# A change to a kernel

A Trainium2 kernel in Tile. Each change is traced through the code before it is run; then its result is given, and at the end why.

## The inputs

From the reference program:

~~~python
D_MODEL = 1024
BATCH = 1
SEQ = 1024
DEPTH = 1
PLE_DIM = 256
ATTN_HEADS = 8
ATTN_KV_HEADS = 2
ATTN_HEAD_DIM = 64
ATTN_GROUPS = ATTN_HEADS // ATTN_KV_HEADS
WINDOW = 128
ATTN_BLOCK = 128
ROPE_THETA = 10000.0
DN_HEADS = 4
DN_HEAD_DIM = 128
DN_CONV = 4
DN_CHUNK = 64
D_FF = 4 * D_MODEL
EPS = 1e-6
ATTN_Q = ATTN_HEADS * ATTN_HEAD_DIM
ATTN_KV = ATTN_KV_HEADS * ATTN_HEAD_DIM
DN_W = DN_HEADS * DN_HEAD_DIM
MIX_WIDTH = ATTN_Q + DN_W
SPLIT_SIZES = (ATTN_Q, ATTN_KV, ATTN_KV, DN_W, DN_W, DN_W, DN_W, DN_HEADS, DN_HEADS)
D_IN = sum(SPLIT_SIZES)
CONV_CH = 3 * DN_W
kernel_name = "hybrid_swa_sink_gated_deltanet_block"
_drawn_inputs = setup_inputs
def setup_inputs(seed: int = 0) -> dict:
    key = jax.random.key(seed)
    ks = jax.random.split(key, 20)
    f32 = jnp.float32
    nrm = lambda k, shape, s: jax.random.normal(k, shape, f32) * s
    gain = lambda k, shape: 1.0 + 0.02 * jax.random.normal(k, shape, f32)
    dt = jnp.exp(jax.random.uniform(ks[6], (DEPTH, DN_HEADS), f32, np.log(1e-3), np.log(1e-1)))
    return {
        "x": nrm(ks[0], (BATCH, SEQ, D_MODEL), 1.0),
        "p": nrm(ks[1], (DEPTH, BATCH, SEQ, PLE_DIM), 1.0),
        "norm_mix": gain(ks[2], (DEPTH, D_MODEL)),
        "w_in": nrm(ks[3], (DEPTH, D_MODEL, D_IN), D_MODEL ** -0.5),
        "conv_w": nrm(ks[4], (DEPTH, DN_CONV, CONV_CH), DN_CONV ** -0.5),
        "a_log": jnp.log(jax.random.uniform(ks[5], (DEPTH, DN_HEADS), f32, 1.0, 16.0)),
        "dt_bias": dt + jnp.log(-jnp.expm1(-dt)),
        "dn_norm": gain(ks[7], (DEPTH, DN_HEAD_DIM)),
        "sinks": nrm(ks[8], (DEPTH, ATTN_HEADS), 0.5),
        "w_o": nrm(ks[9], (DEPTH, MIX_WIDTH, D_MODEL), MIX_WIDTH ** -0.5),
        "norm_mlp": gain(ks[10], (DEPTH, D_MODEL)),
        "w_up": nrm(ks[11], (DEPTH, D_MODEL, D_FF), D_MODEL ** -0.5),
        "w_down": nrm(ks[12], (DEPTH, D_FF, D_MODEL), D_FF ** -0.5),
        "norm_ple": gain(ks[13], (DEPTH, D_MODEL)),
        "w_ple_gate": nrm(ks[14], (DEPTH, D_MODEL, D_MODEL), D_MODEL ** -0.5),
        "w_ple_proj": nrm(ks[15], (DEPTH, PLE_DIM, D_MODEL), PLE_DIM ** -0.5),
        "norm_final": gain(ks[16], (D_MODEL,)),
    }
def setup_inputs(seed=0):
    import zlib
    import numpy as np
    out = dict(_drawn_inputs(seed))
    spreads = {}
    factors = {'norm_mix': 4.063,
     'dn_norm': 6.792,
     'sinks': 200.0,
     'norm_mlp': 11.824,
     'norm_ple': 200.0,
     'norm_final': 23.547,
     'p': 8.0,
     'w_ple_gate': 8.0,
     'w_ple_proj': 8.0}
    for name, (base, spread) in spreads.items():
        noise = np.random.default_rng([zlib.crc32(name.encode()), seed]).standard_normal(out[name].shape)
        drawn = base * np.exp(spread * noise) if base else spread * noise
        out[name] = __import__('jax').numpy.asarray(drawn.astype(out[name].dtype))
    for name, factor in factors.items():
        out[name] = (out[name] * factor).astype(out[name].dtype)
    return out
~~~

## The kernel

This version passes the check below. Parts that the changes do not touch are left out, as marked.

~~~python
from contextlib import ExitStack
import numpy as np
import concourse.bass as bass
import concourse.tile as tile
from concourse import bacc, mybir
from concourse.bass_utils import run_bass_kernel_spmd
from concourse._compat import with_exitstack
F32 = mybir.dt.float32
F32R = mybir.dt.float32r
AF = mybir.ActivationFunctionType
ALU = mybir.AluOpType
AX = mybir.AxisListType
PSUM = bass.MemoryType.PSUM
DRAM = bass.MemoryType.DRAM
P = 128
D = 1024
S = 1024
NT = 8
KT = 8
HB = 512
FF = 4096
EPS = 1e-6
NEG = -1.0e30
CQ, CKV, CDQ, CDK, CDV, CDZ = 0, 512, 776, 1288, 1800, 2312
NKV = 264
WN = 2 * NKV
K_ID, K_LE, K_OFF, K_SEL, K_GT, K_END = 0, 128, 256, 320, 384, 512
class Event:
    done = False
class Banks:
    def __init__(self, n):
        self.n = n
    @property
    def done(self):
        return self.n > 0
class Flow:
    def __init__(self):
        self.now, self.tasks, self.filler, self.hold = 0.0, [], None, None
    def add(self, *gens):
        self.tasks += [[g, self.now] for g in gens]
    def step(self):
        for x in self.tasks:
            w = x[1]
            if w.done if isinstance(w, (Event, Banks)) else w <= self.now:
                try:
                    w = next(x[0])
                    x[1] = w if isinstance(w, (Event, Banks)) else self.now + w
                except StopIteration:
                    self.tasks.remove(x)
                return
        if self.filler and (self.hold is None or self.hold.done):
            try:
                self.hold = next(self.filler)
            except StopIteration:
                self.filler = None
            return
        self.now = min(x[1] for x in self.tasks if not isinstance(x[1], (Event, Banks)))
    def run(self, *events):
        while not all(e.done for e in events) if events else self.tasks:
            self.step()
class Pe:
    def __init__(self, tc, flow):
        self.tc, self.flow = tc, flow
    def matmul(self, o, lh, rh, **k):
        n = int(np.prod(rh.shape[1:]))
        us = 4 * n / 2400 * lh.shape[-1] / P if lh.dtype == F32 else max(n, 256) / 2400
        self.tc.nc.tensor.matmul(o, lh, rh, **k)
        self.flow.now += us
    def transpose(self, o, x, i):
        self.tc.nc.tensor.transpose(o, x, i)
        self.flow.now += 0.11
def bc(ap, dim, n):
    a = ap.unsqueeze(dim)
    shape = list(a.shape)
    shape[dim] = n
    return a.to_broadcast(shape)
@with_exitstack
def hybrid_block(ctx, tc, t, out):
    nc = tc.nc
    V, A, G, SY = nc.vector, nc.scalar, nc.gpsimd, nc.sync
    flow = Flow()
    T = Pe(tc, flow)
    cnt = [0]
    def nm(s):
        cnt[0] += 1
        return f"{s}{cnt[0]}"
    def pool(name, bufs=1, **k):
        return ctx.enter_context(tc.tile_pool(name=name, bufs=bufs, **k))
    cp = pool("cp")
    wraw = pool("wraw", bufs=2)
    wsp = pool("wsp", bufs=4)
    keep = pool("keep")
    cvp = pool("cvp", bufs=2)
    dram = pool("dram", space=DRAM)
    ps = {}
    def bank(p):
        return p.tile([P, 512], F32, tag="b", name=nm("bk"))
    ring = {}
    def psum(ctx, **bufs):
        for k, n in bufs.items():
            ring[k] = Banks(n)
            ps[k] = ctx.enter_context(tc.tile_pool(name=nm(f"ps{k}"), bufs=n, space=PSUM))
    psum(ctx, g=3)
    def banks(names):
        return [bank(ps[i]) for i in names]
    def take(k):
        live = ring[k]
        while live.n == 0:
            yield live
        live.n -= 1
        b = bank(ps[k])
        def free():
            live.n += 1
        return b, free
    def ctile(shape, name, dt=F32):
        return cp.tile(shape, dt, tag=name, name=name)
    R1 = keep.tile([P, 8192], F32R, tag="R1", name="R1")
    H = keep.tile([P, 6180], F32, tag="H", name="H")
    def part(tag, dt=F32):
        return keep.tile([P, 2048], dt, tag=tag, name=nm(tag))
    AT = [part("AT0"), part("AT1")]
    Z = part("Z")
# ... lines 123 to 128 left out
    mhalf = ctile([P, 16], "mhalf")
    A.activation(mhalf, ones[:, 0:16], AF.Copy, scale=-0.5)
    gmix = ctile([P, KT], "gmix")
    A.dma_start(gmix, t["norm_mix"])
    gmlp, gple = ctile([P, KT], "gmlp"), ctile([P, KT], "gple")
    cw = ctile([P, 12, 4], "cw")
    G.dma_start(cw, t["conv_w"])
# ... lines 136 to 139 left out
    mgt = cvp.tile([P, HB], F32, tag="cv", name="mgt")[:, :P]
    G.dma_start(mgt, t["con"][:, K_GT:])
    G.dma_start(gmlp, t["norm_mlp"])
    G.dma_start(gple, t["norm_ple"])
    nea = rows[:, 0:4]
    dtb = rows[:, 4:8]
    sinkB = rows[:, 8:16]
    normw = rows[:, 16:144]
    nsink = ctile([P, 8], "nsink")
    V.tensor_scalar(nsink, sinkB, -1.0, None, op0=ALU.mult)
    ba = ctile([P, NT, 8], "ba")
    rstd = ctile([P, NT], "rstd")
    halo = ctile([P, 12, 3], "halo")
    V.memset(halo, 0.0)
    XD = [dram.tile([64, 1024], F32, tag=f"XD{i}", name=f"XD{i}") for i in range(2)]
    def split(hi, lo, src, lo_eng):
        A.copy(hi, src)
        lo_eng.tensor_tensor(lo, src, hi.bitcast(F32), op=ALU.subtract)
    def wunit(src, n=512, lo_eng=None, sp=None, raw=None):
        if raw is None:
            raw = wraw.tile([P, WN], F32, tag="raw", name=nm("raw"))
        SY.dma_start(raw[:, :n], src)
        w = (sp or wsp).tile([P, 2, 512 if sp else WN], F32R, tag="w", name=nm("w"))
        split(w[:, 0, :n], w[:, 1, :n], raw[:, :n], lo_eng or G)
        return w[:, :, :n]
    PASSES = ((0, 0), (0, 1), (1, 0))
    def mm3(o, lh, rh, first, last):
        for i, (a, b) in enumerate(PASSES):
            T.matmul(o, lh(a), rh(b), start=first and i == 0, stop=last and i == 2)
    def mm3h(o, lh, rh, first, last):
        for i, (a, b) in enumerate(PASSES):
            for x in range(2):
                cs = slice(x * 256, x * 256 + 256)
                T.matmul(o[:, cs], lh(a), rh(b)[:, cs], start=first and i == 0 and x == 0,
                         stop=last and i == 2 and x == 1)
    def uview(u, b, kt):
        o = (b * KT + kt) * HB
        return u[:, o:o + HB]
    def gemm_a(c0, u, evac, names, n=512, lo_eng=None, step=None, done=None, after=None, raws=None):
        bs = []
        for k in names:
            bs.append((yield from take(k)))
        for kt in range(KT):
            if step:
                step(kt)
            if 2 * n > WN:
                w, o = wunit(t["w_in"][kt * P:(kt + 1) * P, c0:c0 + n], n, lo_eng, raw=raws and raws(kt)), 0
            elif kt % 2 == 0:
                w, o = wunit2(t["w_in"], kt // 2, c0, lo_eng, n), 0
            else:
                o = n
            for m in range(4):
                mm3(bs[m][0][:, :n], lambda a: uview(u, a, kt)[:, m * P:(m + 1) * P],
                    lambda b: w[:, b, o:o + n], kt == 0, kt == KT - 1)
                yield
        if done:
# ... lines 196 to 198 left out
        for m in range(4):
            evac(m, bs[m][0])
            bs[m][1]()
    def ahead(mark):
        return tc.high_priority(tc.cur_priority - mark)
    def wunit2(src, k2, c0, lo_eng=None, n=256):
        raw = wraw.tile([P, WN], F32, tag="raw", name=nm("raw"))[:, :2 * n]
        SY.dma_start(raw.rearrange("p (k n) -> p k n", k=2),
                     src.rearrange("(k p) n -> p k n", p=P)[:, k2 * 2:k2 * 2 + 2, c0:c0 + n])
        w = wsp.tile([P, 2, WN], F32R, tag="w", name=nm("w"))[:, :, :2 * n]
        split(w[:, 0], w[:, 1], raw, lo_eng or G)
        return w
    def gemm_b2(c0, u, evac, lo_eng=None, mm=None):
        for g in range(2):
            f = []
            bs = []
            for _ in range(2):
                b, free = yield from take("g")
                bs.append(b)
                f.append(free)
            for kt in range(KT):
                if kt % 2 == 0:
                    w = wunit2(t["w_in"], kt // 2, c0 + g * 256, lo_eng)
                for m in range(2):
                    o = kt % 2 * 256 + m * P
                    (mm or mm3)(bs[m], lambda a: w[:, a, o:o + P], lambda b: uview(u, b, kt),
                         kt == 0, kt == KT - 1)
                    if kt < KT - 1 or m == 0:
                        yield
            evac(g, bs)
            f[0]()
            f[1]()
            yield
    def gemm_a2(src, c0, u, evac, lo_eng=None, step=None, done=None):
        for g in range(2):
            f = []
            bs = []
            for _ in range(2):
                b, free = yield from take("g")
                bs.append(b)
                f.append(free)
            for kt in range(KT):
                if step and g == 0:
                    step(kt)
                    done.done = kt == KT - 1
                if kt % 2 == 0:
                    w = wunit2(src, kt // 2, c0 + g * 256, lo_eng)
                o = kt % 2 * 256
                for m in range(4):
                    for i, (a, b) in enumerate(PASSES):
                        T.matmul(bs[m // 2][:, m % 2 * 256:m % 2 * 256 + 256],
                                 uview(u, a, kt)[:, m * P:(m + 1) * P], w[:, b, o:o + 256],
                                 start=kt == 0 and i == 0 and m % 2 == 0,
                                 stop=kt == KT - 1 and i == 2 and m % 2 == 1)
                    if m % 2 and (kt < KT - 1 or m == 1):
                        yield
            for m in range(4):
# ... lines 256 to 258 left out
            yield
    rsb = [None, ctile([P, HB], "rsb")]
    def slot(n):
        return AT[n // 4][:, n % 4 * HB:(n % 4 + 1) * HB]
    def u_step(hb, u, eng):
        def step(kt):
            acc = rsb[hb]
            xr = slot(4 * hb + kt % (4 if hb else 8)) if kt else acc
            SY.dma_start(xr, t["xT"][kt * P:(kt + 1) * P, hb * HB:(hb + 1) * HB])
            g = gmix[:, kt:kt + 1]
            A.activation(uview(u, 0, kt), xr, AF.Copy, scale=g)
            V.scalar_tensor_tensor(uview(u, 1, kt), xr, g, uview(u, 0, kt).bitcast(F32),
                                   op0=ALU.mult, op1=ALU.subtract)
            A.activation(xr, xr, AF.Square)
            if kt:
                eng.tensor_tensor(acc, acc, xr, op=ALU.add)
        return step
    def u_rstd(hb, xp):
        acc = rsb[hb]
        b, free = yield from take("e")
        for tt in range(4):
            T.matmul(b[:, tt:tt + 1], acc[:, tt * P:(tt + 1) * P], ones[:, 0:1],
                     start=True, stop=True)
        ms = xp.tile([P, 4], F32, tag="ms", name=nm("ms"), bufs=2)
        V.tensor_scalar(ms, b[:, 0:4], 1.0 / D, EPS, op0=ALU.mult, op1=ALU.add)
        r = rstd[:, hb * 4:hb * 4 + 4]
        G.tensor_tensor(r, ms, mhalf[:, 0:4], op=ALU.pow)
        free()
    def row_bc(r, dg=None):
        rh = cp.tile([P, 2, 4], F32R, tag="rh", name=nm("rh"))
        split(rh[:, 0], rh[:, 1], r, V)
        if dg is None:
            dg = wsp.tile([P, 2, WN], F32R, tag="w", name=nm("dg"))[:, :, :HB]
        for i in range(2):
            V.tensor_tensor(dg[:, i].rearrange("p (t s) -> p t s", t=4), bc(ident, 1, 4),
                            bc(rh[:, i].bitcast(F32), 2, P), op=ALU.mult)
        return dg
    def rows_rstd(hb):
        dg = row_bc(rstd[:, hb * 4:hb * 4 + 4])
        yield 4.75
        b, free = yield from take("e")
        for i in range(2):
            T.matmul(b, onesR, dg[:, i], start=i == 0, stop=i == 1)
        A.copy(rsb[hb], b)
        free()
    def rs(tt):
        return rstd[:, tt:tt + 1]
    def conv_evac(kind, hb, dst, cvp):
        def evac(g, bs):
# ... lines 308 to 313 left out
            for m in (2 * g, 2 * g + 1):
                x, j = dst[:, m], kind * 4 + m
                cv = cvp.tile([P, HB], F32, tag="cv", name=nm("cv"))
# ... lines 317 to 323 left out
    def h4(ap):
        return ap.rearrange("p (h s) -> p h s", h=4)
    XW = 4 * (HB + 3)
# ... lines 327 to 329 left out
    def z_evac(hb):
        def evac(m, g, b):
            V.tensor_scalar(zs[:, m, g * 256:g * 256 + 256], b, rs(hb * 4 + m), None, op0=ALU.mult)
            if m == 3 and g:
                z_gate(zs)
        return evac
    def z_gate(zz):
        A.activation(zz, zz, AF.Silu)
        for i in range(4):
            z = zz[:, i].rearrange("p (h d) -> p h d", h=4)
            G.tensor_tensor(z, z, bc(normw, 1, 4), op=ALU.mult)
    px = ExitStack()
    dn = px.enter_context(tc.tile_pool(name="dn", bufs=1))
    up0 = tc.tile_pool(name="up0", bufs=1)
    U0 = up0.__enter__().tile([P, 8192], F32R, tag="U0", name="U0")
# ... lines 345 to 347 left out
    atx = tc.tile_pool(name="atp", bufs=1, side="right")
    atp = atx.__enter__()
    tab = atp.tile([P, 2, NT, 32], F32, tag="tab", name="tab")
    G.dma_start(tab, t["rope"])
    amask = atp.tile([P, 256], F32, tag="amask", name="amask")
    G.dma_start(amask, t["amask"])
    rsb[0] = atp.tile([P, HB], F32, tag="rsb", name="rsb0")
    vA = atp.tile([P, NT, P], F32, tag="vA", name="vA")
    kH = atp.tile([P, 2, 5, P], F32R, tag="kH", name="kH")
    kL = atp.tile([P, 2, 5, P], F32R, tag="kL", name="kL")
# ... lines 358 to 360 left out
    def kv_evac(hb):
        def evac(m, b):
            tt = hb * 4 + m
            kraw[tt] = scr[:, 1024 + m * P:1024 + (m + 1) * P]
            A.activation(kraw[tt], b[:, 0:P], AF.Copy, scale=rs(tt))
            A.activation(vA[:, tt], b[:, P:2 * P], AF.Copy, scale=rs(tt))
            A.activation(ba[:, tt], b[:, 2 * P:NKV], AF.Copy, scale=rs(tt))
        return evac
    def aq_evac(hb):
        def evac(m, g, b):
            tt = hb * 4 + m
            A.copy(slot(tt)[:, g if isinstance(g, slice) else slice(g * 256, g * 256 + 256)], b)
        return evac
    def rope(x, n, tt, eng, dup=None):
        o = 0 if n == 8 else 1536
        ra, rb = (scr[:, o + i * n * 64:o + (i + 1) * n * 64].rearrange("p (h e d) -> p h e d", h=n, e=2)
# ... lines 377 to 391 left out
    def key_prep(tt):
        kr = kraw.pop(tt)
        k2 = scr[:, 1792:2048]
        rope(kr, 2, tt, G, k2)
        yield 3.96
        b, free = yield from take("e")
        b2 = b[:, 0:2 * P].rearrange("p (v s) -> p v s", v=2)
        for kv in range(2):
            T.transpose(b2[:, kv], k2[:, kv * P:(kv + 1) * P], ident)
        for j in (tt % 4 + 1, 0) if tt == 3 else (tt % 4 + 1,):
            split(kH[:, :, j], kL[:, :, j], b2, V)
        free()
    def q_rope(tt):
        rope(slot(tt), 8, tt, G)
    def att_q(n):
# ... lines 407 to 410 left out
        qT = atp.tile([P, 2, 4, P], F32R, tag="qT", name=nm("qT"), bufs=1)
# ... lines 412 to 419 left out
    def att_scores(n, gp, kv, qT):
        lo = 0 if n else P
        h0 = kv * 4 + gp * 2
        st = lambda x: atp.tile([P, 2], F32, tag=x, name=nm(x), bufs=4)
        b, free = yield from take("d")
        mx, sm = st("mx"), st("sm")
        s = atp.tile([P, 2, 257], F32, tag="s", name=nm("s"), bufs=3)
# ... lines 427 to 445 left out
    def att_pt(n, kv, s):
        b, free = yield from take("d")
        b = b.rearrange("p (k g s) -> p k g s", k=2, g=2)
        kbs = slice(0 if n else 1, 2)
        for kb in range(kbs.start, 2):
            for i in range(2):
                T.transpose(b[:, kb, i], s[:, i, kb * P:(kb + 1) * P], ident)
        pt = atp.tile([P, 2, 2, P], F32, tag="pt", name=nm("pt"), bufs=2)
        (A.copy if kv else V.tensor_copy)(pt[:, kbs], b[:, kbs])
        free()
        return pt
    def att_pv(n, gp, pts, b):
        kbs = (0, 1) if n else (1,)
        for kb in kbs:
            for kv in range(2):
                T.matmul(b[kv * 64:kv * 64 + 64, gp * 256:gp * 256 + 256],
                         vA[:, n - 1 + kb, kv * 64:kv * 64 + 64],
                         pts[kv][:, kb].rearrange("p g s -> p (g s)"),
                         start=kb == kbs[0], stop=kb == kbs[-1])
        if gp:
            A.copy(slot(n), b)
# ... lines 467 to 494 left out
    def dt_(shape, name, p=dn, bufs=None, dt=F32):
        return p.tile(shape, dt, tag=name, name=nm(name), bufs=bufs)
# ... lines 497 to 500 left out
    def scalars(s, hb):
# ... lines 502 to 506 left out
        V.tensor_scalar(beta, beta, 1.0, None, op0=ALU.add)
# ... lines 508 to 511 left out
        V.tensor_tensor(e_, e_, a_, op=ALU.min)
        V.tensor_scalar(a_, a_, 0.0, None, op0=ALU.max)
        A.activation(e_, e_, AF.Exp)
        V.tensor_scalar(f_, e_, 2.0, None, op0=ALU.add)
        V.reciprocal(f_, f_)
        V.tensor_tensor(e_, e_, f_, op=ALU.mult)
        V.tensor_tensor(f_, e_, e_, op=ALU.mult)
# ... lines 519 to 521 left out
        V.scalar_tensor_tensor(g_, g_, 1.0, e_, op0=ALU.add, op1=ALU.mult)
        V.scalar_tensor_tensor(g_, g_, 2.0, a_, op0=ALU.mult, op1=ALU.add)
        V.tensor_tensor(v44(g_), v44(g_), bc(nea, 1, 4), op=ALU.mult)
# ... lines 525 to 527 left out
        V.tensor_tensor(gl, g_, gh.bitcast(F32), op=ALU.subtract)
# ... lines 529 to 537 left out
        s["LD"] = dram.tile([64, 1024], F32, tag="LD", name=nm("LD"), bufs=2)
        s["XD"] = XD[hb]
        s["BD"] = dram.tile([16, P], F32, tag="BD", name=nm("BD"), bufs=2)
    def norms(s, q, k):
        b, free = yield from take("e")
        sq = dt_([P, 2, 4, P], "rD", bufs=1, dt=F32R).bitcast(F32).rearrange("p i h c -> p i (h c)")
# ... lines 544 to 557 left out
        for tt in range(4):
# ... lines 559 to 579 left out
        G.tensor_tensor(rk, ssk, mhalf, op=ALU.pow)
# ... lines 581 to 586 left out
        G.tensor_tensor(cc, ssq, mhalf, op=ALU.pow)
# ... lines 588 to 590 left out
        def decay(tt):
            rD = dt_([P, 2, 4, P], "rD", bufs=1, dt=F32R)
            for i, g in enumerate(("gh", "gl")):
                G.tensor_tensor(rD[:, i], bc(mle, 1, 4),
                                bc(s[g][:, tt * 4:tt * 4 + 4].bitcast(F32), 2, P), op=ALU.mult)
            return rD
        rD = decay(0)
        yield 3.3
        for tt in range(4):
# ... lines 600 to 629 left out
    def inverse(s, g):
        if g:
            LS = dt_([P, 2, 4, P], "rD", bufs=1, dt=F32R).bitcast(F32).rearrange("p i h c -> p (i h c)")
            XS = dt_([P, 4, P], "et", bufs=1).rearrange("p h c -> p (h c)")[:, 0:256]
        else:
            LS, XS = dt_([P, 1024], "LS", bufs=1), dt_([P, 256], "XS", bufs=1)
# ... lines 636 to 650 left out
    def merge(s, tt):
        KE, X = s["KE"][tt], Xt[tt % 2]
# ... lines 653 to 656 left out
        w = lambda name, one=0: dt_([P, 4, 64], name if one else f"{name}{tt % 2}", du, bufs=1)
        def mm4(o, lh, rh):
            for h in range(4):
                for r in rr:
                    T.matmul(o[r, h], lh(r, h), rh(r, h), start=True, stop=True)
        XT, bo = w("XT"), w("bo", 1)
        X, XT = XT, X
        V.transpose(fl(X), fl(XT))
        G.tensor_tensor(bo, bc(offL, 1, 4), bc(bbt, 2, 64), op=ALU.mult)
# ... lines 666 to 668 left out
        Y = w("Y", 1)
        V.tensor_tensor(Y, b0, bo, op=ALU.mult)
        yield 1.15
        lo, up = rr
# ... lines 673 to 683 left out
        V.tensor_tensor(X4[lo], X[lo], b2[lo], op=ALU.subtract)
# ... lines 685 to 687 left out
        V.tensor_tensor(X4[up], b3[up], bc(bbt, 2, 64)[up], op=ALU.mult)
# ... lines 689 to 694 left out
    def load_x(s, tt):
        X = Xt[tt % 2]
        xd = s["XD"].rearrange("(t h b) (j i) -> t b j h i", t=4, h=4, j=32)
        for blk in range(4):
            c0 = (blk % 2) * 32
            SY.dma_start(X[blk * 32:blk * 32 + 32, :, c0:c0 + 32], xd[tt, blk])
    def prep(s, hb, tt, grp, q, k, v, res):
        sl = slice(3 + tt * P, 3 + (tt + 1) * P)
        TT = s["KE"][tt][:, grp * 2:grp * 2 + 2]
# ... lines 704 to 732 left out
        W = None
        if hb + tt:
            W = dt_([P, 2, P], "W", du, bufs=3)
# ... lines 736 to 741 left out
        for tt in range(4):
# ... lines 743 to 817 left out
        def merges():
            yield start
            load_x(s, 0)
            load_x(s, 1)
            yield 2.7
            for tt in range(4):
                yield from merge(s, tt)
                merged[tt].done = True
        def preps():
            for n in range(8):
                if (hb, n // 2) not in DIRECT:
                    yield merged[n // 2]
                if n > 2:
                    yield used[n - 3]
                yield from prep(s, hb, n // 2, n % 2, q, k, v, res)
                ready[n].done = True
            prepped.done = hb == 1
        return [scan(s, hb, g, q, k, res, ready, merged, used, gate) for g in range(2)] + [preps(), merges()]
    def mix_split(hb, g0):
        a = dn0 if g0 else h4(AT[hb]).rearrange("p t (g s) -> p t g s", g=4)
        for g in range(4):
            hi, lo = (uview(R1, i, g0 + g).rearrange("p (t s) -> p t s", t=4) for i in range(2))
            split(hi, lo, a[:, :, g], G)
    def z1_evac(m, g, b):
        V.tensor_scalar(z1[0][:, m, g * 256:g * 256 + 256], b, rs(4 + m), None, op0=ALU.mult)
        if m == 3 and g:
            z_gate(z1[0])
    def hT(hb, j, n=1):
        x, o = (H, XW + j * HB) if hb == 0 else (H, j * HB) if j < 4 else (AT[1], (j - 4) * HB)
        return x[:, o:o + n * HB]
    def w_out(hb):
# ... lines 849 to 851 left out
        def rhs(b, kt):
            return dn1[b][:, kt - 4] if hb and kt > 3 else uview(R1, b, kt)
        def steps(g, bs, ks):
            for kt in ks:
                if kt % 2 == 0:
# ... lines 857 to 869 left out
        held = []
# ... lines 871 to 893 left out
    def projections():
        yield from gemm_a(CQ, U0, lambda m, b: aq_evac(0)(m, slice(None), b), "gggd", lo_eng=V,
                          step=u_step(0, U0, G), done=x_done[0],
                          raws=lambda kt: H[:, kt * 512:kt * 512 + 512])
        yield from gemm_a(CKV, U0, kv_evac(0), "gggd", n=NKV, lo_eng=V,
                          after=rstd_done[0])
        kv_done[0].done = True
        yield from gemm_b2(CDK, U0, conv_evac(1, 0, k0, cvp), V, mm3)
        yield from gemm_a2(t["w_in"], CQ, U1, aq_evac(1), lo_eng=G, step=u_step(1, U1, G),
                           done=x_done[1])
        yield rope_done[0]
        yield from gemm_a(CKV, U1, kv_evac(1), "gggd", n=NKV, lo_eng=V,
                          after=rstd_done[1])
        kv_done[1].done = True
        yield from gemm_b2(CDQ, U0, conv_evac(0, 0, q0, cvp), V, mm3)
        dk_done[0].done = True
        yield from gemm_b2(CDV, U0, conv_evac(2, 0, v0, cvp), V, mm3h)
        yield rope_done[1]
        yield from gemm_a2(t["w_in"], CDZ, U0, z_evac(0), G)
        up0.__exit__(None, None, None)
        dl = px.enter_context(tc.tile_pool(name="dl", bufs=1))
        k1, q1, v1 = X1 = [dt_([P, 4, HB + 3], f"x{i}1", dl) for i in "kqv"]
        x1.extend(X1)
        z_done[0].done = True
        yield from gemm_b2(CDK, U1, conv_evac(1, 1, k1, cvp), G, mm3h)
        yield from gemm_b2(CDQ, U1, conv_evac(0, 1, q1, cvp), G, mm3h)
        dk_done[1].done = True
        yield from gemm_b2(CDV, U1, conv_evac(2, 1, v1, cvp), V, mm3h)
        yield opened
        yield from gemm_a2(t["w_in"], CDZ, U1, z1_evac, G)
# ... lines 924 to 926 left out
        mix_split(0, 4)
        dn1.extend(h4(part(x, F32R)) for x in ("AT0", "Z"))
        mixed.done = True
        yield from w_out(0)
        mix_split(1, 0)
        yield from w_out(1)
    b = bank(ps["e"])
    for _ in range(9):
        nc.tensor.matmul(b[:, 0:P], ones, ones, start=True, stop=True)
    DIRECT = {(0, 1), (0, 2), (0, 3), (1, 0), (1, 1)}
# ... lines 937 to 939 left out
    def prepare(hb):
        yield x_done[hb]
        if hb == 0:
            A.copy(mgtR, mgt)
            A.activation(nea, nea, AF.Exp)
            V.tensor_scalar(nea, nea, -1.0, None, op0=ALU.mult)
        yield 2.68
        yield from u_rstd(hb, atp)
        h = slice(hb * 4, hb * 4 + 4)
        V.tensor_scalar(r8[:, h], rstd[:, h], 0.125, None, op0=ALU.mult)
        rstd_done[hb].done = True
# ... lines 951 to 953 left out
        for tt in range(hb * 4, hb * 4 + 4):
# ... lines 955 to 961 left out
    def attend():
        for hb in range(2):
            yield rope_done[hb]
            yield from attention(range(hb * 4, hb * 4 + 4))
            att_done[hb].done = True
    def chain(hb, qk, place):
        s = s01[hb]
        yield kv_done[hb]
        if hb:
            yield inv_done[0]
        yield from scalars(s, hb)
        yield dk_done[hb]
        q, k = qk()
        yield 5.5
        yield from norms(s, q, k)
        yield from pre(s, q, k, place)
        inv_done[hb].done = True
    flow.filler = projections()
    flow.add(prepare(0), chain(0, lambda: (q0, k0), lambda tt: (dn, ())), prepare(1), attend())
    flow.run(z_done[0], att_done[0], att_done[1], inv_done[0])
    atx.__exit__(None, None, None)
    psx.close()
    psum(psx, d=2, e=3)
    dx = px.enter_context(tc.tile_pool(name="dx", bufs=1, side="right"))
    du = px.enter_context(tc.tile_pool(name="du", bufs=2, side="right"))
    St = dt_([P, 4, P], "St", du, bufs=1)
    Xt = [dt_([P, 4, 64], f"Xt{i}", du, bufs=1) for i in range(2)]
    for x in Xt:
        G.memset(x, 0.0)
    z1.append(dt_([P, 4, HB], "z1", dx))
    opened.done = True
    def half(hb, *a):
        left = pairs(s01[hb], hb, *a)
        n = [len(left)]
        def counted(g):
            yield from g
            n[0] -= 1
            pairs_done[hb].done = n[0] == 0
        return [counted(g) for g in left]
    place1 = lambda tt: (dx, ()) if tt < 2 else (dn, (used[0][tt * 2 - 4], used[0][tt * 2 - 3]))
    left = half(0, q0, k0, v0, inv_done[0], z_done[0], used[0])
    flow.add(left[3], left[1], chain(1, lambda: (x1[1], x1[0]), place1), left[0], left[2])
    flow.run(pairs_done[0], dk_done[1])
    k1, q1, v1 = x1
    left = half(1, q1, k1, v1, inv_done[1], mixed, used[1])
    flow.add(left[1], left[0], left[3], left[2])
    flow.run()
    px.close()
    px = ExitStack()
    mt0p = px.enter_context(tc.tile_pool(name="mt0p", bufs=1))
    atp2 = px.enter_context(tc.tile_pool(name="atp2", bufs=1))
    wdn = px.enter_context(tc.tile_pool(name="wdn", bufs=6))
    M = [mt0p.tile([P, 8192], F32R, tag="M0", name="M0"), R1]
    aT = atp2.tile([P, 2, 4, S], F32R, tag="aT", name="aT")
    rB = [rsb[1]]
    FIRST = (4, 5, 0, 1, 2, 3, 6, 7)
    def norm_M(hb):
        for j in FIRST:
            h, g = hT(hb, j), gmlp[:, j:j + 1]
            A.activation(uview(M[hb], 0, j), h, AF.Copy, scale=g)
            V.scalar_tensor_tensor(uview(M[hb], 1, j), h, g, uview(M[hb], 0, j).bitcast(F32),
                                   op0=ALU.mult, op1=ALU.subtract)
    def rows_M(hb):
        for j in range(KT):
            x = cvp.tile([P, HB], F32, tag="cv", name=nm("sq")) if j else rB[hb]
            A.activation(x, hT(hb, j), AF.Square)
            if j:
                V.tensor_tensor(rB[hb], rB[hb], x, op=ALU.add)
        yield
        b, r = bank(ps["w"]), rstd[:, hb * 4:hb * 4 + 4]
        for tt in range(4):
            T.matmul(b[:, tt:tt + 1], rB[hb][:, tt * P:(tt + 1) * P], ones[:, 0:1], start=True, stop=True)
        V.tensor_scalar(r, b[:, 0:4], 1.0 / D, EPS, op0=ALU.mult, op1=ALU.add)
        G.tensor_tensor(r, r, mhalf[:, 0:4], op=ALU.pow)
        yield
        b, dg = bank(ps["w"]), row_bc(r, aT[:, :, 3, HB:])
        yield
        for i in range(2):
            T.matmul(b, onesR, dg[:, i], start=i == 0, stop=i == 1)
        A.copy(rB[hb], b)
    mark = tc.cur_priority
    while flow.filler:
        flow.step()
    psx.close()
    psum(px, y=4, w=1)
    zr, hn = part("Z"), part("AT0")
    rB.append(zr[:, 0:HB])
    with ahead(mark):
        norm_M(0)
        for _ in rows_M(0):
            pass
    norm_M(1)
    par = [1]
    def bank2():
        par[0] = (par[0] + 1) % 8
        return bank(ps["gygygywy"[par[0]]])
    def quad():
        par[0] = 1 - min(par[0], 1)
        return banks("gggw" if par[0] else "yyyy")
    def relu2(b, m, hb):
        if m % 2:
            r = cvp.tile([P, 512], F32, tag="cv", name=nm("r"))
        else:
            r = zr[:, D + 512 * hb:D + 512 * hb + 512]
        V.scalar_tensor_tensor(r, b, 0.0, rB[hb], op0=ALU.max, op1=ALU.mult)
        A.activation(r, r, AF.Square)
        hi = aT[:, 0, m, hb * HB:(hb + 1) * HB]
        lo = aT[:, 1, m, hb * HB:(hb + 1) * HB]
        split(hi, lo, r, G)
    def late(bs):
        yield from rows_M(1)
        for m in range(2):
            relu2(bs[m], m, 1)
        yield
    for c in range(FF // 512):
        for mp in range(2):
            bs = quad() if c else banks(("wyyy", "gggy")[mp])
            order = range(KT // 2) if c + mp else [k // 2 for k in FIRST[::2]]
            for i, k2 in enumerate(order):
                w = wunit2(t["w_up"], k2, c * 512 + mp * 256, G if k2 % 2 else V)
                if not c and mp:
                    for _ in range((0, 1, 2, 3).count(i)):
                        next(steps, None)
                for kk in range(2):
                    kt = k2 * 2 + kk
                    for hb in range(2):
                        for m in range(2):
                            o = kk * 256 + m * P
                            mm3(bs[hb * 2 + m], lambda a: w[:, a, o:o + P],
                                lambda b: uview(M[hb], b, kt), i + kk == 0, i * 2 + kk == KT - 1)
            if c + mp == 0:
                rows_M(1)
            for hb in range(2):
                if c + mp == 0 and hb:
                    steps = late(bs[2:])
                    continue
                for m in range(2):
                    relu2(bs[hb * 2 + m], mp * 2 + m, hb)
        for nh in range(2):
            wd = []
            for hb in range(2):
                bs = quad()
                for kt in range(4):
                    if hb == 0:
                        wd.append(wunit(t["w_down"][c * 512 + kt * P:c * 512 + (kt + 1) * P,
                                                    nh * 512:(nh + 1) * 512],
                                        sp=wdn, lo_eng=G if kt % 2 else V))
                    for m in range(4):
                        mm3(bs[m], lambda a: wd[kt][:, a, m * P:(m + 1) * P],
                            lambda b: aT[:, b, kt, hb * HB:(hb + 1) * HB], kt == 0, kt == 3)
                for m in range(4):
                    h = hT(hb, nh * 4 + m)
                    V.tensor_tensor(h, bs[m], h, op=ALU.add)
    WG = {}
    for kt in range(KT):
        for nh in range(2):
            i = kt * 2 + nh
            o = (i % 8) * 1024
            m = M[i // 8]
            raw = wdn.tile([P, 512], F32, tag="rawg", name=nm("rawg"), bufs=2)
            SY.dma_start(raw, t["w_gate"][kt * P:(kt + 1) * P, nh * 512:(nh + 1) * 512])
            hi, lo = m[:, o:o + 512], m[:, o + 512:o + 1024]
            A.activation(hi, raw, AF.Copy, scale=gple[:, kt:kt + 1])
            V.scalar_tensor_tensor(lo, raw, gple[:, kt:kt + 1], hi.bitcast(F32), op0=ALU.mult, op1=ALU.subtract)
            WG[kt, nh] = (hi, lo)
    WP = {}
    for kt in range(2):
        for nh in range(2):
            WP[kt, nh] = wunit(t["w_proj"][kt * P:(kt + 1) * P, nh * 512:(nh + 1) * 512])
    gF, sg = zr[:, 0:D], zr[:, D:2 * D]
    A.dma_start(gF, t["norm_final"].partition_broadcast(P))
    aTf = aT.rearrange("p b m s -> p (b m s)")
    for tt in range(NT):
        nT = aTf[:, (tt % 4) * 2048:(tt % 4 + 1) * 2048].rearrange("p (b k s) -> p b k s", b=2, k=KT)
        hb, ts = tt // 4, slice(tt % 4 * P, tt % 4 * P + P)
        hs_ = [hT(hb, j, 4).rearrange("p (j s) -> p j s", j=4)[:, :, ts] for j in (0, 4)]
        hv, c2, cg, c = hn[:, tt % 2 * D:(tt % 2 + 1) * D], ba[:, tt, 0:2], ba[:, tt, 2:3], ba[:, tt, 3:4]
        for q in range(2):
            hi, lo = (nT[:, i, q * 4:q * 4 + 4] for i in range(2))
            split(hi, lo, hs_[q], V)
        for q in range(2):
            b = bank2()
            for i in range(4):
                T.transpose(b[:, i * P:(i + 1) * P], hs_[q][:, i], ident)
            A.activation(hv[:, q * 512:q * 512 + 512], b, AF.Square, accum_out=c2[:, q:q + 1])
            V.tensor_copy(hv[:, q * 512:q * 512 + 512], b)
        V.tensor_tensor(cg, c2[:, 0:1], c2[:, 1:2], op=ALU.add)
        V.tensor_scalar(cg, cg, 1.0 / D, EPS, op0=ALU.mult, op1=ALU.add)
        G.tensor_tensor(cg, cg, mhalf[:, 0:1], op=ALU.pow)
        pr = wraw.tile([P, WN], F32, tag="raw", name=nm("pr"))
        SY.dma_start(pr[:, 0:256].rearrange("p (k s) -> p k s", k=2),
                     t["pT"].rearrange("(k p) s -> p k s", p=P)[:, :, tt * P:(tt + 1) * P])
        pw = wdn.tile([P, 2, 512], F32R, tag="w", name=nm("pw"))
        split(pw[:, 0, 0:256], pw[:, 1, 0:256], pr[:, 0:256], V)
        pT = pw.rearrange("p b (k s) -> p b k s", k=4)
        bp = [bank2() for _ in range(2)]
        for nh in range(2):
            for kt in range(2):
                mm3(bp[nh], lambda a: pT[:, a, kt], lambda b: WP[kt, nh][:, b], kt == 0, kt == 1)
        last = tt == NT - 1
        ssq = ba[:, tt, 4:8]
        for i, (o, n) in enumerate(((0, 512), (512, 256), (768, 256)) if last else ((0, 512), (512, 512))):
            bg = bank2()
            nh, r = divmod(o, 512)
            cs, rs_ = slice(o, o + n), slice(r, r + n)
            for kt in range(KT):
                mm3(bg[:, :n], lambda a: nT[:, a, kt], lambda b: WG[kt, nh][b][:, rs_], kt == 0, kt == KT - 1)
            A.activation(sg[:, cs], bg[:, :n], AF.Sigmoid, scale=cg)
            V.tensor_tensor(sg[:, cs], sg[:, cs], bp[nh][:, rs_], op=ALU.mult)
            (V if last else G).tensor_tensor(hv[:, cs], hv[:, cs], sg[:, cs], op=ALU.add)
            if last:
                A.activation(sg[:, cs], hv[:, cs], AF.Square, accum_out=ssq[:, i:i + 1])
                if i < 2:
                    G.tensor_tensor(hv[:, cs], hv[:, cs], gF[:, cs], op=ALU.mult)
        orow = out[tt * P:(tt + 1) * P]
        if not last:
            A.activation(sg, hv, AF.Square, accum_out=c)
            V.tensor_scalar(c, c, 1.0 / D, EPS, op0=ALU.mult, op1=ALU.add)
            G.tensor_tensor(c, c, mhalf[:, 0:1], op=ALU.pow)
            V.scalar_tensor_tensor(hv, hv, c, gF, op0=ALU.mult, op1=ALU.mult)
            SY.dma_start(orow, hv)
            continue
        V.tensor_tensor(ssq[:, 3:4], ssq[:, 0:1], ssq[:, 1:2], op=ALU.add)
        V.tensor_scalar(ssq[:, 3:4], ssq[:, 3:4], 1.0 / D, EPS, op0=ALU.mult, op1=ALU.add)
        V.scalar_tensor_tensor(c, ssq[:, 2:3], 1.0 / D, ssq[:, 3:4], op0=ALU.mult, op1=ALU.add)
        G.tensor_tensor(c, c, mhalf[:, 0:1], op=ALU.pow)
        A.activation(hv[:, 0:512], hv[:, 0:512], AF.Copy, scale=c)
        V.scalar_tensor_tensor(hv[:, 768:], hv[:, 768:], c, gF[:, 768:], op0=ALU.mult, op1=ALU.mult)
        V.tensor_scalar(hv[:, 512:768], hv[:, 512:768], c, None, op0=ALU.mult)
        A.dma_start(orow[:, 0:512], hv[:, 0:512])
        SY.dma_start(orow[:, 512:], hv[:, 512:])
    px.close()
def _consts():
    c = np.zeros((P, K_END), np.float32)
# ... lines 1196 to 1203 left out
    q = i[:, None]
    kk = np.arange(256)[None, :] - P
    amask = np.where((kk <= q) & (q - kk < 128), 0.0, NEG).astype(np.float32)
    half = 32
    inv = (np.float32(1.0) / np.power(np.float32(10000.0),
# ... lines 1209 to 1213 left out
def _layout(inp):
# ... lines 1215 to 1222 left out
    d = dict(
        xT=f["x"][0].T, pT=f["p"][0, 0].T,
        norm_mix=f["norm_mix"][0].reshape(KT, P).T,
        w_in=w_in,
        conv_w=f["conv_w"][0].T.reshape(12, P, 4).transpose(1, 0, 2),
        rows=rows, w_o=np.concatenate([wo_a, wo[512:]], axis=0),
        norm_mlp=f["norm_mlp"][0].reshape(KT, P).T, w_up=f["w_up"][0], w_down=f["w_down"][0],
        norm_ple=f["norm_ple"][0].reshape(KT, P).T, w_gate=f["w_ple_gate"][0], w_proj=f["w_ple_proj"][0],
        norm_final=f["norm_final"], con=con, amask=amask, rope=tab,
    )
    return {k: np.ascontiguousarray(v) for k, v in d.items()}
def kernel(**inputs):
    arrays = _layout(inputs)
    nc = bacc.Bacc("TRN2", target_bir_lowering=False, num_devices=1)
    t = {k: nc.dram_tensor(f"in_{k}", a.shape, F32, kind="ExternalInput").ap()
         for k, a in arrays.items()}
    out = nc.dram_tensor("out", (S, D), F32, kind="ExternalOutput").ap()
    with tile.TileContext(nc, schedule_with_timeline_sim=True) as tc:
        hybrid_block(tc, t, out)
    r = run_bass_kernel_spmd(nc, [{f"in_{k}": a for k, a in arrays.items()}], core_ids=[0])
    return np.asarray(r.results[0]["out"]).reshape(1, S, D)
~~~

## The check

Each version is built for the chip and then run in the instruction-level simulator with its race detector on. The run must end, and the outputs must be finite and agree with the reference within bounds. A version can fail by a data race, a semaphore race, a deadlock, NaN or inf, wrong values, a read of memory that it has not written, or a refusal by the build. The simulator fills memory that was never written with NaN and refuses most reads of bytes that still belong to an earlier tile. Tile gives a tile its slot at its first write; tiles of one tag take their slots in the order in which the code first writes them, while other ready work may be reordered; a deadlock over slots is found when the kernel is built.

## Change 1, to the kernel above

~~~diff
--- before.py
+++ after.py
@@ -1008,34 +1008,28 @@
     flow.run()
     px.close()
     px = ExitStack()
-    mt0p = px.enter_context(tc.tile_pool(name="mt0p", bufs=1))
-    atp2 = px.enter_context(tc.tile_pool(name="atp2", bufs=1))
-    wdn = px.enter_context(tc.tile_pool(name="wdn", bufs=6))
-    M = [mt0p.tile([P, 8192], F32R, tag="M0", name="M0"), R1]
-    aT = atp2.tile([P, 2, 4, S], F32R, tag="aT", name="aT")
-    rB = [rsb[1]]
-    FIRST = (4, 5, 0, 1, 2, 3, 6, 7)
-    def norm_M(hb):
-        for j in FIRST:
-            h, g = hT(hb, j), gmlp[:, j:j + 1]
-            A.activation(uview(M[hb], 0, j), h, AF.Copy, scale=g)
-            V.scalar_tensor_tensor(uview(M[hb], 1, j), h, g, uview(M[hb], 0, j).bitcast(F32),
-                                   op0=ALU.mult, op1=ALU.subtract)
-    def rows_M(hb):
+    mt = px.enter_context(tc.tile_pool(name="mt", bufs=8))
+    ux = ExitStack()
+    uw = ux.enter_context(tc.tile_pool(name="uw", bufs=1))
+    rB = [rsb[1], uw.tile([P, HB], F32, tag="rB", name="rB1")]
+    AD = [dram.tile([P, 2048], F32, tag=f"AD{n}", name=f"AD{n}") for n in range(16)]
+    def mpart():
+        return mt.tile([P, 2048], F32R, tag="T", name=nm("T"))
+    def tmp(i, n=HB):
+        p, tag, w = ((cvp, "cv", HB), (wraw, "raw", WN), (uw, "o", HB))[i]
+        return p.tile([P, w], F32, tag=tag, name=nm("t"), bufs=3 if i == 2 else None)[:, :n]
+    def rows_M(hb, eng):
         for j in range(KT):
             x = cvp.tile([P, HB], F32, tag="cv", name=nm("sq")) if j else rB[hb]
             A.activation(x, hT(hb, j), AF.Square)
             if j:
-                V.tensor_tensor(rB[hb], rB[hb], x, op=ALU.add)
-        yield
+                eng.tensor_tensor(rB[hb], rB[hb], x, op=ALU.add)
         b, r = bank(ps["w"]), rstd[:, hb * 4:hb * 4 + 4]
         for tt in range(4):
             T.matmul(b[:, tt:tt + 1], rB[hb][:, tt * P:(tt + 1) * P], ones[:, 0:1], start=True, stop=True)
         V.tensor_scalar(r, b[:, 0:4], 1.0 / D, EPS, op0=ALU.mult, op1=ALU.add)
         G.tensor_tensor(r, r, mhalf[:, 0:4], op=ALU.pow)
-        yield
-        b, dg = bank(ps["w"]), row_bc(r, aT[:, :, 3, HB:])
-        yield
+        b, dg = bank(ps["w"]), row_bc(r)
         for i in range(2):
             T.matmul(b, onesR, dg[:, i], start=i == 0, stop=i == 1)
         A.copy(rB[hb], b)
@@ -1044,13 +1038,113 @@
         flow.step()
     psx.close()
     psum(px, y=4, w=1)
+    def cols(x, i):
+        return x[:, i * HB:(i + 1) * HB]
+    X = {}
+    def first_half(i):
+        for p, j in ((1, 2 * i), (2, 2 * i + 1)):
+            h, g, (hi, lo) = hT(0, j), gmlp[:, j:j + 1], (cols(x, i) for x in X[p])
+            A.activation(hi, h, AF.Copy, scale=g)
+            V.scalar_tensor_tensor(lo, h, g, hi.bitcast(F32), op0=ALU.mult, op1=ALU.subtract)
+    def second_half(i):
+        j, k = 2 * i, 2 * i + 1
+        gj, gk = gmlp[:, j:j + 1], gmlp[:, k:k + 1]
+        t1, t2, t3, t4 = tmp(0), tmp(1), tmp(2), tmp(2)
+        G.tensor_tensor(t1, hT(1, j), hT(0, j), op=ALU.subtract)
+        A.activation(t1, t1, AF.Copy, scale=gj)
+        A.activation(t3, hT(1, j), AF.Copy, scale=gj)
+        V.scalar_tensor_tensor(t2, hT(1, k), gk, t1, op0=ALU.mult, op1=ALU.subtract)
+        V.scalar_tensor_tensor(t3, hT(1, k), gk, t3, op0=ALU.mult, op1=ALU.subtract)
+        V.scalar_tensor_tensor(t4, hT(0, k), gk, t2, op0=ALU.mult, op1=ALU.subtract)
+        for p, t, e in ((6, t2, V), (7, t3, G), (5, t1, G), (4, t4, V)):
+            hi, lo = (cols(x, i) for x in X[p])
+            split(hi, lo, t, e)
+        hi, lo = (cols(x, i) for x in X[3])
+        A.activation(hi, hT(1, k), AF.Copy, scale=gk)
+        V.scalar_tensor_tensor(lo, hT(1, k), gk, hi.bitcast(F32), op0=ALU.mult, op1=ALU.subtract)
+    class Quad:
+        def __init__(self, n):
+            self.n = n
+            self.b = {}
+            raw = uw.tile([P, 8, 256], F32, tag="raw8", name=nm("raw8"), bufs=2)
+            for i in range(2):
+                SY.dma_start(raw[:, 4 * i:4 * i + 4],
+                             t["w_up"].rearrange("(k p) n -> p k n", p=P)[:, 4 * i:4 * i + 4, n * 256:n * 256 + 256])
+            r = raw.rearrange("p (i j) (f c) -> p j f i c", j=2, f=2)
+            self.A11, self.A12, self.A21, self.A22 = r[:, 0, 0], r[:, 1, 0], r[:, 0, 1], r[:, 1, 1]
+            self.S1, self.S2 = (uw.tile([P, 4, P], F32, tag=x, name=nm(x)) for x in ("S1", "S2"))
+        def product(self, p, b, src, eng, first=True):
+            if first:
+                self.b[b] = bank(ps[("yyyy", "gggw")[self.n % 2][b]])
+            w = wsp.tile([P, 2, WN], F32R, tag="w", name=nm("w")) if p in (1, 6, 2, 7, 5) else \
+                uw.tile([P, 2, HB], F32R, tag="we", name=nm("w"))
+            w = w[:, :, :HB].rearrange("p b (i c) -> p b i c", i=4)
+            split(w[:, 0], w[:, 1], src, eng)
+            for i in range(4):
+                mm3(self.b[b], lambda a: w[:, a, i], lambda b: cols(X[p][b], i), first and i == 0, i == 3)
+        def put(self, r, f, hb, src=None):
+            V.scalar_tensor_tensor(r, r if src is None else src, 0.0, rB[hb], op0=ALU.max, op1=ALU.mult)
+            A.activation(r, r, AF.Square)
+            o = f * 1024 + hb * HB
+            SY.dma_start(AD[self.n][:, o:o + HB], r)
+        def p1(self):
+            self.product(1, 0, self.A11, V)
+            self.s = tmp(0)
+            A.copy(self.s, self.b[0])
+        def p6(self):
+            V.tensor_tensor(self.S1, self.A21, self.A22, op=ALU.add)
+            V.tensor_tensor(self.S2, self.S1, self.A11, op=ALU.subtract)
+            self.product(6, 1, self.S2, V)
+            self.U2 = tmp(2)
+            V.tensor_tensor(self.U2, self.b[1], self.s, op=ALU.add)
+        def p2(self):
+            self.product(2, 0, self.A12, G, False)
+            self.put(tmp(1), 0, 0, self.b[0])
+        def rest(self):
+            b, U2 = self.b, self.U2
+            V.tensor_tensor(self.A21, self.A11, self.A21, op=ALU.subtract)
+            self.product(7, 1, self.A21, V, False)
+            U3 = tmp(2)
+            V.tensor_tensor(U3, b[1], self.s, op=ALU.add)
+            self.product(5, 2, self.S1, V)
+            r = tmp(1)
+            V.tensor_tensor(r, b[2], U3, op=ALU.add)
+            self.put(r, 1, 1)
+            self.product(4, 3, self.A22, G)
+            V.tensor_tensor(U3, b[3], U3, op=ALU.add)
+            self.put(U3, 1, 0)
+            V.tensor_tensor(self.A12, self.A12, self.S2, op=ALU.subtract)
+            self.product(3, 2, self.A12, V, False)
+            V.tensor_tensor(U2, b[2], U2, op=ALU.add)
+            self.put(U2, 0, 1)
+    X[1], X[2], X[6], X[7] = ([mpart(), mpart()] for _ in range(4))
+    with ahead(mark):
+        for i in range(4):
+            first_half(i)
+        rows_M(0, V)
+    X[5] = [R1[:, 2048:4096], R1[:, 6144:8192]]
+    X[3] = [R1[:, 0:2048], R1[:, 4096:6144]]
+    X[4] = [part("AT0", F32R), part("Z", F32R)]
+    qs = [Quad(0), Quad(1)]
+    for i in range(4):
+        second_half(i)
+    for q in qs:
+        q.p1()
+    for q in qs:
+        q.p2()
+    rows_M(1, G)
+    for q in qs:
+        q.p6()
+        q.rest()
+    for n in range(2, 16):
+        q = Quad(n)
+        q.p1()
+        q.p6()
+        q.p2()
+        q.rest()
+    ux.close()
+    wdn = px.enter_context(tc.tile_pool(name="wdn", bufs=5))
     zr, hn = part("Z"), part("AT0")
-    rB.append(zr[:, 0:HB])
-    with ahead(mark):
-        norm_M(0)
-        for _ in rows_M(0):
-            pass
-    norm_M(1)
     par = [1]
     def bank2():
         par[0] = (par[0] + 1) % 8
@@ -1058,45 +1152,17 @@
     def quad():
         par[0] = 1 - min(par[0], 1)
         return banks("gggw" if par[0] else "yyyy")
-    def relu2(b, m, hb):
-        if m % 2:
-            r = cvp.tile([P, 512], F32, tag="cv", name=nm("r"))
-        else:
-            r = zr[:, D + 512 * hb:D + 512 * hb + 512]
-        V.scalar_tensor_tensor(r, b, 0.0, rB[hb], op0=ALU.max, op1=ALU.mult)
-        A.activation(r, r, AF.Square)
-        hi = aT[:, 0, m, hb * HB:(hb + 1) * HB]
-        lo = aT[:, 1, m, hb * HB:(hb + 1) * HB]
-        split(hi, lo, r, G)
-    def late(bs):
-        yield from rows_M(1)
-        for m in range(2):
-            relu2(bs[m], m, 1)
-        yield
     for c in range(FF // 512):
-        for mp in range(2):
-            bs = quad() if c else banks(("wyyy", "gggy")[mp])
-            order = range(KT // 2) if c + mp else [k // 2 for k in FIRST[::2]]
-            for i, k2 in enumerate(order):
-                w = wunit2(t["w_up"], k2, c * 512 + mp * 256, G if k2 % 2 else V)
-                if not c and mp:
-                    for _ in range((0, 1, 2, 3).count(i)):
-                        next(steps, None)
-                for kk in range(2):
-                    kt = k2 * 2 + kk
-                    for hb in range(2):
-                        for m in range(2):
-                            o = kk * 256 + m * P
-                            mm3(bs[hb * 2 + m], lambda a: w[:, a, o:o + P],
-                                lambda b: uview(M[hb], b, kt), i + kk == 0, i * 2 + kk == KT - 1)
-            if c + mp == 0:
-                rows_M(1)
-            for hb in range(2):
-                if c + mp == 0 and hb:
-                    steps = late(bs[2:])
-                    continue
-                for m in range(2):
-                    relu2(bs[hb * 2 + m], mp * 2 + m, hb)
+        aT = []
+        for f in range(4):
+            a = mpart()
+            raw = wdn.tile([P, S], F32, tag="ra", name=nm("ra"), bufs=2) if c else None
+            for x in range(1 if c else 2):
+                o = slice(0, S) if c else slice(x * HB, x * HB + HB)
+                r = raw if c else wraw.tile([P, WN], F32, tag="raw", name=nm("ra"))[:, :HB]
+                SY.dma_start(r, AD[2 * c + f // 2][:, f % 2 * S + o.start:f % 2 * S + o.stop])
+                split(a[:, o], a[:, S + o.start:S + o.stop], r, G if f % 2 else V)
+            aT.append(a)
         for nh in range(2):
             wd = []
             for hb in range(2):
@@ -1105,10 +1171,10 @@
                     if hb == 0:
                         wd.append(wunit(t["w_down"][c * 512 + kt * P:c * 512 + (kt + 1) * P,
                                                     nh * 512:(nh + 1) * 512],
-                                        sp=wdn, lo_eng=G if kt % 2 else V))
+                                        sp=wdn if c + nh else None, lo_eng=G if kt % 2 else V))
                     for m in range(4):
                         mm3(bs[m], lambda a: wd[kt][:, a, m * P:(m + 1) * P],
-                            lambda b: aT[:, b, kt, hb * HB:(hb + 1) * HB], kt == 0, kt == 3)
+                            lambda b: aT[kt][:, b * S + hb * HB:b * S + hb * HB + HB], kt == 0, kt == 3)
                 for m in range(4):
                     h = hT(hb, nh * 4 + m)
                     V.tensor_tensor(h, bs[m], h, op=ALU.add)
@@ -1116,8 +1182,9 @@
     for kt in range(KT):
         for nh in range(2):
             i = kt * 2 + nh
-            o = (i % 8) * 1024
-            m = M[i // 8]
+            if i > 7 and i % 2 == 0:
+                wg = mpart()
+            m, o = (R1, i * 1024) if i < 8 else (wg, i % 2 * 1024)
             raw = wdn.tile([P, 512], F32, tag="rawg", name=nm("rawg"), bufs=2)
             SY.dma_start(raw, t["w_gate"][kt * P:(kt + 1) * P, nh * 512:(nh + 1) * 512])
             hi, lo = m[:, o:o + 512], m[:, o + 512:o + 1024]
@@ -1130,9 +1197,8 @@
             WP[kt, nh] = wunit(t["w_proj"][kt * P:(kt + 1) * P, nh * 512:(nh + 1) * 512])
     gF, sg = zr[:, 0:D], zr[:, D:2 * D]
     A.dma_start(gF, t["norm_final"].partition_broadcast(P))
-    aTf = aT.rearrange("p b m s -> p (b m s)")
     for tt in range(NT):
-        nT = aTf[:, (tt % 4) * 2048:(tt % 4 + 1) * 2048].rearrange("p (b k s) -> p b k s", b=2, k=KT)
+        nT = mpart().rearrange("p (b k s) -> p b k s", b=2, k=KT)
         hb, ts = tt // 4, slice(tt % 4 * P, tt % 4 * P + P)
         hs_ = [hT(hb, j, 4).rearrange("p (j s) -> p j s", j=4)[:, :, ts] for j in (0, 4)]
         hv, c2, cg, c = hn[:, tt % 2 * D:(tt % 2 + 1) * D], ba[:, tt, 0:2], ba[:, tt, 2:3], ba[:, tt, 3:4]
~~~

### Trace

1. The hunks in order.
 - Pools `mt0p`, `atp2` and the early `wdn` go. `mt` (8 slots of 8 KiB, tag "T") and `uw` (tags "rB", "o"×3, "raw8"×2, S1, S2, "we") come, with sixteen DRAM tiles `AD`.
 - `rows_M` loses its yields, takes an engine, and calls `row_bc(r)` with no `dg`.
 - The up projection becomes seven block products (`first_half`, `second_half`, `Quad`) over PSUM y=4, g=3, w=1, called in a fixed order.
 - `ux` closes, and `wdn` (5 bufs) opens with an added "ra" tag.
 - The down loop reads `AD` and splits it into `mpart()` tiles; `wd` for c=0, nh=0 comes from `wsp`.
 - `WG` uses R1 and four `mpart()` tiles; `nT` is an `mpart()`.

2. Is the algebra right? `r[:, j, f]` makes A11 even k with f=0, A12 odd k with f=0, A21 even with f=1, A22 odd with f=1. Blocks of B: B11=hT(0,2i), B21=hT(0,2i+1), B12=hT(1,2i), B22=hT(1,2i+1).
 - t1=B12−B11, t2=B22−t1, t3=B22−B12, t4=B21−t2.
 - b0 holds P1, then P1+P2, which is C11 and goes to `put(…,0,0)`.
 - U2=P6+P1, U3=P6+P7+P1, C22=P5+U3, C21=U3+A22·t4 (sign absorbed in t4), C12=U2+P5+P3 with S4=A12−S2.
 All four match the usual seven-product form. Each of the four `put` calls names the right f and hb, at offset f·1024+hb·512.

3. Do accumulations keep their PSUM bits? p1 starts with `first and i == 0`; p2 then writes the same bank with first=False, so on the chip, by the `has_written` bits, it adds. P6 then P7 do so in b1, and P5 then P3 in b2. `A.copy(self.s, self.b[0])` reads the bank after P1's last matmul, which has stop=True (`i == 3` in `product`, `i == 2` in `mm3`). No second group opens in those banks meanwhile.

4. Space. `uw`: 2048+6144+16384+4096+4096 = 32768 B. The later `wdn`: 5·4096+2·2048+2·4096 = 32768 B. The two are not live together. The old `wdn` was 28672 B, and `mt` (65536 B) equals the old M0 plus aT, so growth is 4096 B. The printed pools with `wdn` are wraw 4224, wsp 16896, keep 82080, cvp 4096, mt 65536, wdn 32768: 205600 B. Usable is about 212,800 B, leaving about 7,200 B for `cp`, whose printed tiles take about 2.9 KB. Part of `cp` is in left-out lines (123–128, 136–139), so the total cannot be formed; no refusal is shown.

5. Do the "T" slots suffice? X[1], X[2], X[6], X[7] take eight. The aT tiles follow once the products have read them, four per c. Later four `wg` stay live, and eight `nT` pass through the other four from the free pool. X[4] on AT0 and Z follows the last reads of `dn1`; those lines are partly left out (w_out), but the filler has been run out by then. This closes.

6. New operands: `G.tensor_tensor` in `second_half` and in `rows_M(1, G)` reads SBUF only. The PSUM reads are on V and A, one PSUM input per V instruction (`b[2], U3`; `b[1], self.s`). Legal.

7. Does the tag "cv" suffice? `cvp = pool("cvp", bufs=2)`, and `tmp(0)` takes from it without changing bufs. The users in code order:
 - `second_half`: t1, four of them, each released after its split.
 - q0.p1: `self.s = tmp(0)`, called s0.
 - q1.p1: s1.
 - `rows_M(1, G)`: seven tiles x, for j=1..7.
 s0 is last read by `V.tensor_tensor(U3, b[1], self.s, …)` in q0.rest, and s1 by the same line in q1.rest. Both lines come after `rows_M(1, G)`. So when x for j=1 wants a slot, both slots are held by s0 and s1, and x must wait for U3 of q0 or of q1.

8. Can q0's U3 run ahead of `rows_M(1)`, which would release s0? Its chain is p6, then p7. p6 calls `product(6, 1, …)`, and since 6 is in `(1, 6, 2, 7, 5)`, its weight is `wsp.tile(… tag="w")`. The `wsp` sequence is: q0 p1, q1 p1, q0 p2, q1 p2, then inside `rows_M(1)` `row_bc(r)` with `dg is None`, hence `wsp.tile([P, 2, WN], F32R, tag="w", …)`, then q0 p6. Tiles of one tag are first written in code order, so q0's p6 weight is written only after `dg`.

9. What must precede the first write of `dg`? It reads `rh`, split from `r`; `r` comes from the four matmuls over `rB[1]`; `rB[1]` needs the sum over j=1..7, each through an x in "cv". The loop is therefore: x(j=1) waits for a slot of s0 or s1; s0 waits for q0's U3; U3 waits for p6; p6's weight waits behind `dg`; `dg` waits for x(j=1..7). The s1 way is no shorter: q1.p6 also uses a `wsp` tile later than `dg`.

10. Could any line break the loop? Four `wsp` slots do not help, because it is first-write order, not slot count, that holds p6. The old code passed `aT[:, :, 3, HB:]` as `dg`, so it took no `wsp` tile, and its "cv" tiles were not held across `rows_M`. `rows_M(0, V)` runs before any `self.s`, so only the second call is caught. Later quads (n ≥ 2) hold one s each and meet no `rows_M`. Reordering of other ready work does not apply, as each link is a data dependence or tag order.

11. Remaining places, briefly. `AD` writes and reads are tracked DRAM tiles with matching columns: `f % 2 * S` in `AD[2 * c + f // 2]` is f·1024. "o" has three slots: t3 and t4 are freed by their splits; then U2 of q0, its U3, and U2 of q1 fit. `wd` at c=0, nh=0 takes all four `wsp` slots, freed after hb=1.

12. Weighing: the algebra and indices hold up. The circular wait over "cv" and "w" at `rows_M(1, G)` exists on every schedule that respects tag order, and is met while slots are being assigned. The forecast is a deadlock reported at the build.

Verdict before the run: it deadlocks (chance of passing: 6 in 100).

### Result

The version deadlocked.

~~~text
DeadlockException: Deadlock detected!
Tile raw81111_7251 (needed by I-7252, InstDMACopy from kernel.py::1071) is waiting for a slot of tag 'raw8' of pool 'uw' (bufs=2); all of that tag's slots are held by raw81046_6850, raw81049_6855.
Tile S11050_6858 (needed by I-7152, InstTensorTensor from kernel.py::1095) is waiting for a slot of tag 'S1' of pool 'uw' (bufs=1); all of that tag's slots are held by S11047_6853.
Tile Z1377_9229 (needed by I-11607, InstDMACopy from kernel.py::1199) is waiting for a slot of tag 'Z' of pool 'keep' (bufs=1); all of that tag's slots are held by Z1045_6849.
Tile w1099_7133 (needed by I-7134, InstTensorCopy from kernel.py::156) is waiting for a slot of tag 'we' of pool 'uw' (bufs=1); all of that tag's slots are held by w1098_7113.
Tile sq1078_7015 (needed by I-7016, InstActivation from kernel.py::1024) is waiting for a slot of tag 'cv' of pool 'cvp' (bufs=2); all of that tag's slots are held by t1070_6956, t1073_6974.
If the tiles on a line above must be live at the same time, raise bufs= for their tag or give some of them another tag.
  line 1306, in kernel: with tile.TileContext(nc, schedule_with_timeline_sim=True) as tc:
~~~

## Why change 1 failed

Another version passed the same check. Against the failing version (the hunks that bear on the fault; 5 others are left out):

~~~diff
--- before.py
+++ after.py
@@ -1020,7 +1020,7 @@
         return p.tile([P, w], F32, tag=tag, name=nm("t"), bufs=3 if i == 2 else None)[:, :n]
     def rows_M(hb, eng):
         for j in range(KT):
-            x = cvp.tile([P, HB], F32, tag="cv", name=nm("sq")) if j else rB[hb]
+            x = tmp(hb) if j else rB[hb]
             A.activation(x, hT(hb, j), AF.Square)
             if j:
                 eng.tensor_tensor(rB[hb], rB[hb], x, op=ALU.add)
~~~

The message says `sq1078` wants a "cv" slot, and both are held by `t1070` and `t1073`. With `cvp` at bufs=2, those are the two `self.s = tmp(0)` tiles, written by p1 of `Quad(0)` and `Quad(1)`. `sq1078` is the j=1 square of `rows_M(1, G)`, which is called before either `self.s` has its last reader, `V.tensor_tensor(U3, b[1], self.s, op=ALU.add)` in `rest`.

That reader sits behind p6 and p7, whose weights come from `wsp`. In code order those weights follow the `dg` that `row_bc(r)` takes from `wsp` inside `rows_M`. `dg` needs `r`, `r` needs the sum in `rB[1]`, and the sum needs seven "cv" squares.

The deciding rule is that tiles of one tag are first written in code order (a stated rule of the check). The message names the "cv" holders but neither `dg` nor p6's weight, so that link is likely. The waits on `raw8`, `S1`, `we` and `Z` follow from the stalled quads.

The repair's `x = tmp(hb) if j else rB[hb]` puts the hb=1 squares under "raw" in `wraw`. The tiles there come free after p2's `put`, which needs `rB[0]` but not `rB[1]`. This cures the cycle.

On a chip. The build stops while the instructions are being ordered, so no program exists and nothing reaches a chip.

The trace in hindsight. The forecast was right, and for the reported cause. Steps 7 to 9 decided it: step 7 named the two `self.s` tiles as holders of both "cv" slots and the j=1 square as the waiter, as the message prints. Step 8's link through `wsp` and `dg` fits the message but is not named in it. Step 5 leaned on the left-out part of `w_out`, and step 4 could not total `cp`; the printed hunk of the passing version changes no pool, but five hunks are left out, so the room is not settled here. Steps 2 and 6 found no fault in the algebra or operands, and the passing version agrees with the reference.

To carry over. When a change keeps a tile of a small shared tag alive across a helper call, check whether the helper takes tiles of that tag, and whether the held tile's last reader needs another tag (here "w") in which the helper's tile comes first in code order.
